# A change to a kernel

A Trainium2 kernel in Tile for eight cores. Each change is traced through the code before it is run; then its result is given, and at the end why.

## The inputs

From the reference program:

~~~python
D_MODEL = 2048
BATCH = 1
SEQ = 256
DEPTH = 1
HEAD_DIM = 128
MOBA_HEADS = D_MODEL // (2 * HEAD_DIM)
MOBA_BLOCK = 256
MOBA_TOPK = 3
MOBA_Q_CHUNK = 64
DIFF_HEADS = D_MODEL // (4 * HEAD_DIM)
DIFF_V_DIM = 2 * HEAD_DIM
DIFF_Q_BLOCK = 128
ROT_DIM = HEAD_DIM // 4
ROPE_THETA = 500000.0
D_FF = 4 * D_MODEL
PLE_DIM = 256
NORM_EPS = 1e-6
MOBA_WIDTH = MOBA_HEADS * HEAD_DIM
DIFF_QK_WIDTH = DIFF_HEADS * 2 * HEAD_DIM
DIFF_V_WIDTH = DIFF_HEADS * DIFF_V_DIM
IN_WIDTH = 3 * MOBA_WIDTH + 2 * DIFF_QK_WIDTH + DIFF_V_WIDTH + 2 * D_MODEL
kernel_name = "hybrid_moba_diffattn_gated_block"
F32 = jnp.float32
_drawn_inputs = setup_float32
def setup_float32(seed: int = 0) -> dict:
    key = jax.random.key(0)
    ks = jax.random.split(key, 24)
    n = lambda k_, shape, s: jax.random.normal(k_, shape, F32) * s
    gain = lambda k_, dim: 1.0 + 0.02 * jax.random.normal(k_, (DEPTH, dim), F32)
    return {
        "x": n(ks[0], (BATCH, SEQ, D_MODEL), 1.0),
        "p": n(ks[1], (DEPTH, BATCH, SEQ, PLE_DIM), 1.0),
        "w_in": n(ks[2], (DEPTH, D_MODEL, IN_WIDTH), D_MODEL ** -0.5),
        "w_br_moba": n(ks[3], (DEPTH, MOBA_WIDTH, D_MODEL), MOBA_WIDTH ** -0.5),
        "w_br_diff": n(ks[4], (DEPTH, DIFF_V_WIDTH, D_MODEL), DIFF_V_WIDTH ** -0.5),
        "w_out": n(ks[5], (DEPTH, D_MODEL, D_MODEL), D_MODEL ** -0.5),
        "lambda_q1": n(ks[6], (DEPTH, HEAD_DIM), 0.1),
        "lambda_k1": n(ks[7], (DEPTH, HEAD_DIM), 0.1),
        "lambda_q2": n(ks[8], (DEPTH, HEAD_DIM), 0.1),
        "lambda_k2": n(ks[9], (DEPTH, HEAD_DIM), 0.1),
        "diff_subln_g": gain(ks[10], DIFF_V_DIM),
        "g_mix_pre": gain(ks[11], D_MODEL),
        "g_mix_post": gain(ks[12], D_MODEL),
        "w_up": n(ks[13], (DEPTH, D_MODEL, D_FF), D_MODEL ** -0.5),
        "w_down": n(ks[14], (DEPTH, D_FF, D_MODEL), D_FF ** -0.5),
        "g_mlp_pre": gain(ks[15], D_MODEL),
        "g_mlp_post": gain(ks[16], D_MODEL),
        "w_ple_proj": n(ks[17], (DEPTH, PLE_DIM, D_MODEL), PLE_DIM ** -0.5),
        "w_ple_gate": n(ks[18], (DEPTH, D_MODEL, D_MODEL), D_MODEL ** -0.5),
        "g_ple_pre": gain(ks[19], D_MODEL),
        "g_ple_post": gain(ks[20], D_MODEL),
    }
def setup_float32(seed=0):
    import zlib
    import numpy as np
    out = dict(_drawn_inputs(seed))
    spreads = {}
    factors = {'diff_subln_g': 4.232,
     'g_mix_post': 4.345,
     'g_mlp_pre': 13.602,
     'g_mlp_post': 19.779,
     'g_ple_pre': 34.001,
     'g_ple_post': 26.587}
    for name, (base, spread) in spreads.items():
        noise = np.random.default_rng([zlib.crc32(name.encode()), seed]).standard_normal(out[name].shape)
        drawn = base * np.exp(spread * noise) if base else spread * noise
        out[name] = __import__('jax').numpy.asarray(drawn.astype(out[name].dtype))
    for name, factor in factors.items():
        out[name] = (out[name] * factor).astype(out[name].dtype)
    return out
def setup_inputs():
    return {k: jnp.asarray(v).astype(jnp.bfloat16) for k, v in setup_float32(0).items()}
~~~

## The kernel

This version passes the check below.

~~~python
import numpy as np
import ml_dtypes
import concourse.bass as bass
from concourse import mybir
F32 = mybir.dt.float32
BF = mybir.dt.bfloat16
ALU = mybir.AluOpType
ACTF = mybir.ActivationFunctionType
AX = mybir.AxisListType
D = 2048
EPS = 1e-6
LAMBDA_INIT = 0.8 - 0.6
SCALE = 128 ** -0.5
CORES = ("core_a", "core_b", "hbm")
def input_shard_spec():
    return {
        "w_br_moba": (None, None, CORES),
        "w_br_diff": (None, None, CORES),
        "w_out": (None, None, CORES),
        "w_up": (None, None, CORES),
        "w_down": (None, CORES, None),
        "w_ple_proj": (None, None, CORES),
        "w_ple_gate": (None, None, CORES),
    }
def _consts():
    half = 16
    inv = 1.0 / (500000.0 ** (np.arange(half, dtype=np.float32) * 2.0 / 32))
    ang = np.arange(256, dtype=np.float32)[:, None] * inv[None, :]
    cs = np.stack([np.cos(ang), np.sin(ang)], axis=1).reshape(2, 128, 2, half)
    f = np.zeros((128, 64 + 128), np.float32)
    f[:, 0:64] = cs.transpose(1, 0, 2, 3).reshape(128, 64)
    p = np.arange(128)
    f[:, 64:192] = (p[:, None] // 8 == p[None, :] // 8).astype(np.float32) / D
    b = np.zeros((128, 256), np.float32)
    b[:, 0:128] = np.eye(128)
    b[:, 128:256] = np.where(p[None, :] <= p[:, None], 0.0, -1e30)
    m = np.zeros((8, 128, 4), np.float32)
    for r in range(8):
        d = 1.0 if r >= 4 else 0.0
        m[r, :] = [d, 1 - d, d * EPS + (1 - d), d / 256.0]
    return f, b.astype(ml_dtypes.bfloat16), m
def kernel(tc, ins, outs):
    nc = tc.nc
    cf, cb, cm = _consts()
    cf_d = nc.inline_tensor(cf, name="cst_f")
    cb_d = nc.inline_tensor(cb, name="cst_b")
    cm_d = nc.inline_tensor(cm, name="cst_m")
    x, out = ins["x"][0], outs[0][0]
    groups = [list(range(8))]
    with (
        tc.sbuf_pool(name="w", bufs=1) as wp,
        tc.sbuf_pool(name="s", bufs=1) as sp,
        tc.psum_pool(name="ps", bufs=5) as pmm,
        tc.psum_pool(name="pt", bufs=3) as ptp,
    ):
        def mm_tile(shape, dt=F32):
            return pmm.tile(shape, dt, tag="mm", name="mm")
        def tp_tile(shape, dt=F32):
            return ptp.tile(shape, dt, tag="tp", name="tp")
        def st(name, shape, dt=F32):
            return sp.tile(shape, dt, name=name)
        recv = {}
        for h in range(2):
            recv["o", h] = st(f"ro{h}", [128, 8, 2, 128], BF)
            recv["m", h] = st(f"rm{h}", [128, 8, 2, 128], BF)
            recv["mo", h] = st(f"rmo{h}", [128, 256], BF)
            recv["u2", h] = st(f"ru2{h}", [128, 8, 2, 8, 16], BF)
            recv["ff", h] = st(f"rff{h}", [128, 8, 256], BF)
            recv["u3", h] = st(f"ru3{h}", [128, 8, 16, 16], BF)
            recv["e", h] = st(f"re{h}", [128, 256], BF)
            recv["f", h] = st(f"rf{h}", [128, 8, 256], BF)
        keys = list(recv)
        pid = nc.sync.partition_id()
        xa = [wp.tile([128, D], BF, name=f"x{h}", tag=f"x{h}") for h in range(2)]
        for h in range(2):
            nc.sync.dma_start(out=xa[h][:], in_=x[h * 128:(h + 1) * 128, :])
        cbt = st("cbt", [128, 256], BF)
        nc.scalar.dma_start(out=cbt[:], in_=cb_d[:, :])
        ident, maskb = cbt[:, 0:128], cbt[:, 128:256]
        gl = st("gl", [22, 128], BF)
        nc.scalar.dma_start(out=gl[0:16, :], in_=ins["g_mix_pre"][0].rearrange("(k p) -> k p", p=128))
        nc.scalar.dma_start(out=gl[16:18, :], in_=ins["diff_subln_g"][0].rearrange("(k p) -> k p", p=128))
        for i, n in enumerate(["lambda_q1", "lambda_k1", "lambda_q2", "lambda_k2"]):
            nc.gpsimd.dma_start(out=gl[18 + i:19 + i, :], in_=ins[n][0:1, :])
        cft = st("cft", [128, 192])
        nc.scalar.dma_start(out=cft[:], in_=cf_d[:, :])
        bones = cft[:, 64:192]
        win = ins["w_in"][0].rearrange("(k p) f -> p k f", p=128)
        base = nc.sync.snap(pid * 256 + (pid // 4) * 2048, min_val=0, max_val=3072 + 768)
        wqkv = wp.tile([128, 16, 768], BF, name="wqkv", tag="wqkv")
        for kc in range(4):
            for s in range(3):
                nc.sync.dma_start(
                    out=wqkv[:, kc * 4:kc * 4 + 4, s * 256:(s + 1) * 256],
                    in_=win[:, kc * 4:kc * 4 + 4, bass.ds(base + s * 1024, 256)],
                )
        wg = wp.tile([128, 16, 512], BF, name="wg", tag="wg")
        for kc in range(2):
            for s in range(2):
                nc.sync.dma_start(
                    out=wg[:, kc * 8:kc * 8 + 8, s * 256:(s + 1) * 256],
                    in_=win[:, kc * 8:kc * 8 + 8, bass.ds(pid * 256 + (6144 + s * 2048), 256)],
                )
        cmt = st("cmt", [128, 4])
        nc.sync.dma_start(out=cmt[:], in_=cm_d[bass.ds(pid, 1), :, :].rearrange("a p f -> (a p) f"))
        m_, m1_, mb_, ms_ = (cmt[:, i:i + 1] for i in range(4))
        wbr = wp.tile([128, 2, 8, 256], BF, name="wbr", tag="wbr")
        for i, n in enumerate(["w_br_moba", "w_br_diff"]):
            nc.sync.dma_start(out=wbr[:, i], in_=ins[n][0].rearrange("(k p) f -> p k f", p=128))
        xs = []
        for h in range(2):
            t = st(f"xs{h}", [128, 256], BF)
            nc.sync.dma_start(out=t[:], in_=x[bass.ds(pid * 16 + h * 128, 16), :].rearrange("t (c f) -> (t c) f", c=8))
            xs.append(t)
        gt = {}
        for n in ["g_mix_post", "g_mlp_pre", "g_mlp_post", "g_ple_pre", "g_ple_post"]:
            gt[n] = st(n, [128, 256], BF)
            nc.scalar.dma_start(
                out=gt[n][:],
                in_=ins[n][0].rearrange("(c f) -> c f", c=8).partition_broadcast(16),
            )
        pt = st("pt", [128, 2, 256], BF)
        nc.scalar.dma_start(out=pt[:], in_=ins["p"][0, 0].rearrange("(h t) f -> t h f", h=2))
        wpp = wp.tile([128, 2, 256], BF, name="wpp")
        nc.scalar.dma_start(out=wpp[:], in_=ins["w_ple_proj"][0].rearrange("(k p) f -> p k f", p=128))
        with tc.collective(replica_groups=groups, shared_outs=[recv[k][:] for k in keys], sems=len(keys)) as cc:
            sem = dict(zip(keys, cc.sems))
            def send(key, src, **pattern):
                inc = cc.remote_dma_broadcast_einops(recv[key][:], src, remote_sem=sem[key], **pattern)
                cc.wait_inc(sem[key], inc, acquire=[recv[key][:]])
            glp = tp_tile([128, 22], BF)
            nc.tensor.transpose(glp[:], gl[:], ident[0:22, 0:22])
            glT = st("glT", [128, 22])
            nc.vector.tensor_copy(out=glT[:], in_=glp[:])
            ones = st("ones", [128, 128])
            nc.vector.memset(ones[:], 1.0)
            eps_t = st("eps_t", [128, 1])
            nc.vector.memset(eps_t[:], EPS)
            nc.scalar.preload_act_table_set("natural_log_exp_and_others")
            def rsqrt(dst, src, bias, scale):
                nc.scalar.activation(dst, src, ACTF.Ln, bias=bias, scale=scale)
                nc.scalar.activation(dst, dst, ACTF.Exp, scale=-0.5)
            xT = [wp.tile([128, 16, 128], BF, name=f"xT{h}") for h in range(2)]
            rstd0, rq, rh = [], [], []
            for h in range(2):
                for b in range(2):
                    tp = tp_tile([128, 8, 128], BF)
                    for k in range(8):
                        kk = b * 8 + k
                        nc.tensor.transpose(tp[:, k], xa[h][:, kk * 128:(kk + 1) * 128], ident)
                    nc.vector.tensor_tensor(
                        out=xT[h][:, b * 8:b * 8 + 8], in0=tp[:],
                        in1=glT[:, b * 8:b * 8 + 8].unsqueeze(2).broadcast_to([128, 8, 128]), op=ALU.mult)
                sq = wp.tile([128, D], BF, name="sqx", tag="wo")
                ss = st(f"ss0{h}", [128, 1])
                nc.scalar.activation(sq[:], xa[h][:], ACTF.Square, accum_out=ss[:])
                r = st(f"r0{h}", [128, 3])
                rsqrt(r[:, 0:1], ss[:], eps_t[:], 1.0 / D)
                nc.vector.tensor_scalar(r[:, 1:2], r[:, 0:1], SCALE, None, ALU.mult)
                nc.vector.tensor_scalar(r[:, 2:3], r[:, 0:1], 0.5, None, ALU.mult)
                rstd0.append(r[:, 0:1]); rq.append(r[:, 1:2]); rh.append(r[:, 2:3])
            wo = wp.tile([128, 16, 256], BF, name="wo", tag="wo")
            for kc in range(2):
                nc.sync.dma_start(out=wo[:, kc * 8:kc * 8 + 8], in_=ins["w_out"][0].rearrange("(k p) f -> p k f", p=128)[:, kc * 8:kc * 8 + 8])
            wup = wp.tile([128, 16, 1024], BF, name="wup")
            for kc in range(8):
                nc.sync.dma_start(out=wup[:, kc * 2:kc * 2 + 2], in_=ins["w_up"][0].rearrange("(k p) f -> p k f", p=128)[:, kc * 2:kc * 2 + 2])
            pr = st("pr", [128, 2])
            nc.vector.tensor_tensor(out=pr[:], in0=glT[:, 18:22:2], in1=glT[:, 19:22:2], op=ALU.mult)
            lp = tp_tile([128, 2])
            nc.tensor.matmul(lp[:], ones[:], pr[:], start=True, stop=True)
            le = st("le", [128, 2])
            nc.scalar.activation(le[:], lp[:], ACTF.Exp)
            lam = st("lam", [128, 1])
            nc.vector.scalar_tensor_tensor(lam[:], le[:, 0:1], LAMBDA_INIT, le[:, 1:2], ALU.add, ALU.subtract)
            mlam = st("mlam", [128, 1])
            nc.vector.tensor_tensor(out=mlam[:], in0=lam[:], in1=m_, op=ALU.mult)
            coef = st("coef", [128, 2, 2])
            nc.vector.memset(coef[:, 0, 0:1], 1.0)
            nc.vector.tensor_copy(out=coef[:, 0, 1:2], in_=m_)
            nc.vector.tensor_scalar(coef[:, 1, 0:1], mlam[:], -1.0, None, ALU.mult)
            nc.vector.tensor_tensor(out=coef[:, 1, 1:2], in0=m1_, in1=mlam[:], op=ALU.subtract)
            geff = st("geff", [128, 2])
            nc.vector.tensor_scalar(geff[:], glT[:, 16:18], 1.0 - LAMBDA_INIT, -1.0, ALU.mult, ALU.add)
            nc.vector.tensor_scalar(geff[:], geff[:], m_, 1.0, ALU.mult, ALU.add)
            onesm = st("onesm", [128, 128], BF)
            nc.vector.tensor_scalar(onesm[:], ones[:], ms_, None, ALU.mult)
            pq = [mm_tile([128, 512]) for h in range(2)]
            pv = [mm_tile([128, 256]) for h in range(2)]
            for k in range(16):
                for h in range(2):
                    nc.tensor.matmul(pq[h][:], xT[h][:, k], wqkv[:, k, 0:512], start=k == 0, stop=k == 15)
                    nc.tensor.matmul(pv[h][:], xT[h][:, k], wqkv[:, k, 512:768], start=k == 0, stop=k == 15)
            qkT, v = [], []
            for h in range(2):
                cs = cft[:, h * 32:h * 32 + 32].rearrange("p (s f) -> p s f", s=2)
                tab = st(f"tab{h}", [128, 2, 4, 16])
                for s in range(2):
                    nc.vector.tensor_scalar(tab[:, s, 0:2], cs[:, s:s + 1].broadcast_to([128, 2, 16]), rq[h], None, ALU.mult)
                    nc.vector.tensor_scalar(tab[:, s, 2:4], cs[:, s:s + 1].broadcast_to([128, 2, 16]), rstd0[h], None, ALU.mult)
                qk = sp.tile([128, 4, 128], BF, name="qk", tag="qk")
                nc.scalar.activation(qk[:, 0:2], pq[h][:, 0:256].rearrange("p (j d) -> p j d", j=2), ACTF.Copy, scale=rq[h])
                nc.scalar.activation(qk[:, 2:4], pq[h][:, 256:512].rearrange("p (j d) -> p j d", j=2), ACTF.Copy, scale=rstd0[h])
                x12 = pq[h][:].rearrange("p (j d) -> p j d", j=4)[:, :, 0:32].rearrange("p j (a f) -> p j a f", a=2)
                tc_ = st(f"tc{h}", [128, 4, 2, 16])
                ts_ = st(f"ts{h}", [128, 4, 2, 16])
                nc.vector.tensor_tensor(out=tc_[:], in0=x12, in1=tab[:, 0].unsqueeze(2).broadcast_to([128, 4, 2, 16]), op=ALU.mult)
                nc.vector.tensor_tensor(out=ts_[:], in0=x12, in1=tab[:, 1].unsqueeze(2).broadcast_to([128, 4, 2, 16]), op=ALU.mult)
                nc.vector.tensor_tensor(out=qk[:, :, 0:16], in0=tc_[:, :, 0], in1=ts_[:, :, 1], op=ALU.subtract)
                nc.vector.tensor_tensor(out=qk[:, :, 16:32], in0=tc_[:, :, 1], in1=ts_[:, :, 0], op=ALU.add)
                vt = st(f"v{h}", [128, 256], BF)
                nc.scalar.activation(vt[:], pv[h][:], ACTF.Copy, scale=rstd0[h])
                v.append(vt)
                tp = tp_tile([128, 4, 128], BF)
                for j in range(4):
                    nc.tensor.transpose(tp[:, j], qk[:, j], ident)
                qT = st(f"qkT{h}", [128, 4, 128], BF)
                nc.vector.tensor_copy(out=qT[:], in_=tp[:])
                qkT.append(qT)
            for h in range(2):
                nk = (h + 1) * 128
                sc = tp_tile([128, 2, 256])
                for j in range(2):
                    for kt in range(h + 1):
                        last = kt == h
                        nc.tensor.matmul(sc[:, j, kt * 128:(kt + 1) * 128], qkT[h][:, j], qkT[kt][:, 2 + j], start=True, stop=not last)
                        if last:
                            nc.tensor.matmul(sc[:, j, kt * 128:(kt + 1) * 128], ident, maskb, start=False, stop=True)
                nm = st(f"nm{h}", [128, 2])
                nc.vector.tensor_reduce(nm[:], sc[:, :, 0:nk], AX.X, ALU.max, negate=True)
                pr_ = st(f"pr{h}", [128, 2, 256], BF)
                l = st(f"l{h}", [128, 2])
                for j in range(2):
                    nc.scalar.activation(pr_[:, j, 0:nk], sc[:, j, 0:nk], ACTF.Exp, bias=nm[:, j:j + 1], accum_out=l[:, j:j + 1])
                rl = st(f"rl{h}", [128, 2])
                nc.vector.reciprocal(rl[:], l[:])
                wc = st(f"wc{h}", [128, 2, 2])
                nc.vector.tensor_tensor(out=wc[:], in0=coef[:], in1=rl[:].unsqueeze(2).broadcast_to([128, 2, 2]), op=ALU.mult)
                dg = sp.tile([128, 2, 2, 128], BF, name="dg", tag="dg")
                for i in range(2):
                    for j in range(2):
                        nc.vector.tensor_scalar(dg[:, i, j], ident, wc[:, i, j:j + 1], None, ALU.mult)
                at = st(f"at{h}", [128, 2, 2, 128], BF)
                for kt in range(h + 1):
                    ap_ = tp_tile([128, 2, 128])
                    for i in range(2):
                        nc.tensor.matmul(ap_[:].rearrange("p a b -> p (a b)"), pr_[:, i, kt * 128:(kt + 1) * 128], dg[:, i].rearrange("p a b -> p (a b)"), start=i == 0, stop=i == 1)
                    nc.vector.tensor_copy(out=at[:, kt], in_=ap_[:])
                po = tp_tile([128, 2, 128])
                for j in range(2):
                    for kt in range(h + 1):
                        nc.tensor.matmul(po[:, j], v[kt][:, j * 128:(j + 1) * 128], at[:, kt, j], start=kt == 0, stop=kt == h)
                so = st(f"so{h}", [128, 2, 128], BF)
                nc.scalar.activation(so[:], po[:], ACTF.Square)
                pss = tp_tile([128, 128])
                for j in range(2):
                    nc.tensor.matmul(pss[:], onesm[:], so[:, j], start=j == 0, stop=j == 1)
                rb = st(f"rb{h}", [128, 128])
                rsqrt(rb[:], pss[:], mb_, 1.0)
                ot = st(f"ot{h}", [128, 2, 128], BF)
                for j in range(2):
                    nc.vector.scalar_tensor_tensor(ot[:, j], po[:, j], geff[:, j:j + 1], rb[:], ALU.mult, ALU.mult)
                send(("o", h), ot[:], repeat="R p j t -> S p R j t")
            gT = []
            for h in range(2):
                pg = mm_tile([128, 512])
                for k in range(16):
                    nc.tensor.matmul(pg[:], xT[h][:, k], wg[:, k], start=k == 0, stop=k == 15)
                th = sp.tile([128, 4, 128], BF, name="th", tag="th")
                nc.scalar.activation(th[:].rearrange("p a b -> p (a b)"), pg[:], ACTF.Tanh, scale=rh[h])
                tp = tp_tile([128, 4, 128], BF)
                for j in range(4):
                    nc.tensor.transpose(tp[:, j], th[:, j], ident)
                g_ = st(f"gT{h}", [128, 4, 128], BF)
                nc.vector.tensor_scalar(g_[:], tp[:], 0.5, 0.5, ALU.mult, ALU.add)
                gT.append(g_)
            ph = []
            for h in range(2):
                tp = tp_tile([128, 2, 128], BF)
                for k in range(2):
                    nc.tensor.transpose(tp[:, k], pt[:, h, k * 128:(k + 1) * 128], ident)
                pT = st(f"pT{h}", [128, 2, 128], BF)
                nc.vector.tensor_copy(out=pT[:], in_=tp[:])
                pp = tp_tile([128, 256])
                for k in range(2):
                    nc.tensor.matmul(pp[:], pT[:, k], wpp[:, k], start=k == 0, stop=k == 1)
                t = st(f"ph{h}", [128, 256])
                nc.scalar.activation(t[:], pp[:], ACTF.Copy, scale=0.5)
                ph.append(t)
            for h in range(2):
                py = [mm_tile([128, 2, 128]) for i in range(2)]
                o = recv["o", h]
                for i in range(2):
                    for j in range(2):
                        for k in range(8):
                            nc.tensor.matmul(py[i][:, j], wbr[:, i, k, j * 128:(j + 1) * 128], o[:, i * 4 + k // 2, k % 2], start=k == 0, stop=k == 7)
                ta = sp.tile([128, 2, 128], F32, name="ta", tag="ta")
                tb = sp.tile([128, 2, 128], F32, name="tb", tag="tb")
                mx = st(f"mx{h}", [128, 2, 128], BF)
                nc.vector.tensor_tensor(out=ta[:], in0=py[0][:], in1=gT[h][:, 0:2], op=ALU.mult)
                nc.vector.tensor_tensor(out=tb[:], in0=py[1][:], in1=gT[h][:, 2:4], op=ALU.mult)
                nc.vector.tensor_tensor(out=mx[:], in0=ta[:], in1=tb[:], op=ALU.add)
                send(("m", h), mx[:], repeat="R p j t -> S p R j t")
            for h in range(2):
                po = mm_tile([128, 256])
                for k in range(16):
                    nc.tensor.matmul(po[:], recv["m", h][:, k // 2, k % 2], wo[:, k], start=k == 0, stop=k == 15)
                mo = st(f"mo{h}", [128, 256], BF)
                nc.vector.tensor_copy(out=mo[:], in_=po[:])
                send(("mo", h), mo[:], rearrange="R (S t) f -> S (t R) f")
            I32 = mybir.dt.int32
            def rsqrt_dve(name, src):
                a = st(name + "a", [128, 1])
                y = st(name + "y", [128, 1])
                t = st(name + "w", [128, 1])
                nc.vector.tensor_scalar(a[:], src, EPS, None, ALU.add)
                nc.vector.tensor_scalar(y[:].bitcast(I32), a[:].bitcast(I32), 1, None, ALU.logical_shift_right)
                nc.vector.tensor_scalar(y[:].bitcast(I32), y[:].bitcast(I32), -1, 0x5F3759DF, ALU.mult, ALU.add)
                for _ in range(3):
                    nc.vector.scalar_tensor_tensor(t[:], y[:], a[:], y[:], ALU.mult, ALU.mult)
                    nc.vector.tensor_scalar(t[:], t[:], -0.5, 1.5, ALU.mult, ALU.add)
                    nc.vector.tensor_tensor(out=y[:], in0=y[:], in1=t[:], op=ALU.mult)
                return y
            def rstd_of(name, src, dve=False):
                sq = sp.tile([128, 256], BF, name="sqj", tag="sqj", bufs=2)
                ss = st(name + "s", [128, 1])
                nc.scalar.activation(sq[:], src, ACTF.Square, accum_out=ss[:])
                pb = tp_tile([128, 1])
                nc.tensor.matmul(pb[:], bones, ss[:], start=True, stop=True)
                if dve:
                    return rsqrt_dve(name, pb[:])
                r = st(name + "r", [128, 1])
                rsqrt(r[:], pb[:], eps_t[:], 1.0)
                return r
            def add_norm(name, src, g, res):
                r = rstd_of(name, src)
                t = sp.tile([128, 256], F32, name="nt", tag="nt", bufs=2)
                nc.vector.scalar_tensor_tensor(t[:], src, r[:], gt[g][:], ALU.mult, ALU.mult)
                hh = st(name + "h", [128, 256])
                nc.vector.tensor_tensor(out=hh[:], in0=t[:], in1=res, op=ALU.add)
                return hh
            def norm_T(name, hh, g, order):
                r = rstd_of(name, hh[:])
                u = sp.tile([128, 2, 128], BF, name="nu", tag="nu", bufs=2)
                nc.vector.scalar_tensor_tensor(u[:].rearrange("p a b -> p (a b)"), hh[:], r[:], gt[g][:], ALU.mult, ALU.mult)
                tp = tp_tile([128, 2, 128], BF)
                for j in range(2):
                    nc.tensor.transpose(tp[:, j], u[:, j], ident)
                uT = st(name + "T", [128, 256], BF)
                if order == "jct":
                    o_ = uT[:].rearrange("p (j c t) -> p j c t", j=2, c=8)
                else:
                    o_ = uT[:].rearrange("p (t c j) -> p j c t", j=2, c=8)
                nc.vector.tensor_copy(out=o_, in_=tp[:].rearrange("p j (t c) -> p j c t", c=8))
                return uT
            h1 = []
            for h in range(2):
                hh = add_norm(f"n1{h}", recv["mo", h][:], "g_mix_post", xs[h][:])
                h1.append(hh)
                uT = norm_T(f"n2{h}", hh, "g_mlp_pre", "jct")
                send(("u2", h), uT[:].rearrange("p (j c t) -> p j c t", j=2, c=8), repeat="R p j c t -> S p R j c t")
            wdnA = wp.tile([128, 6, D], BF, name="wdnA", tag="wqkv")
            wdnB = wp.tile([128, 2, D], BF, name="wdnB", tag="wbr")
            wdn = [wdnA[:, f] if f < 6 else wdnB[:, f - 6] for f in range(8)]
            for kc in range(8):
                nc.sync.dma_start(out=wdn[kc], in_=ins["w_down"][0].rearrange("(k p) f -> p k f", p=128)[:, kc])
            wpg = wp.tile([128, 16, 256], BF, name="wpg", tag="wg")
            for kc in range(2):
                nc.sync.dma_start(out=wpg[:, kc * 8:kc * 8 + 8], in_=ins["w_ple_gate"][0].rearrange("(k p) f -> p k f", p=128)[:, kc * 8:kc * 8 + 8])
            aT = [st(f"aT{h}", [128, 8, 128], BF) for h in range(2)]
            for h in range(2):
                u2 = recv["u2", h]
                for b in range(2):
                    pz = mm_tile([128, 4, 128])
                    for f in range(4):
                        ff = b * 4 + f
                        for k in range(16):
                            nc.tensor.matmul(pz[:, f].rearrange("p (r t) -> p r t", r=8), wup[:, k, ff * 128:(ff + 1) * 128], u2[:, :, k % 2, k // 2], start=k == 0, stop=k == 15)
                    rz = sp.tile([128, 4, 128], BF, name="rz", tag="rz", bufs=2)
                    nc.scalar.activation(rz[:], pz[:], ACTF.Relu)
                    nc.vector.tensor_tensor(out=aT[h][:, b * 4:b * 4 + 4], in0=pz[:], in1=rz[:], op=ALU.mult)
            for h in range(2):
                fo = wp.tile([128, 4, 512], BF, name=f"fo{h}", tag=f"x{h}")
                for n in range(4):
                    pd = mm_tile([128, 512])
                    for f in range(8):
                        nc.tensor.matmul(pd[:], aT[h][:, f], wdn[f][:, n * 512:(n + 1) * 512], start=f == 0, stop=f == 7)
                    if n % 2:
                        nc.vector.tensor_copy(out=fo[:, n], in_=pd[:])
                    else:
                        nc.scalar.copy(fo[:, n], pd[:])
                send(("ff", h), fo[:].rearrange("p n f -> p (n f)"), rearrange="R (S t) (c f) -> S (t c) R f", sizes={"c": 8})
            h2 = []
            for h in range(2):
                pf = mm_tile([128, 256])
                for r in range(8):
                    nc.tensor.matmul(pf[:], ident, recv["ff", h][:, r], start=r == 0, stop=r == 7)
                hh = add_norm(f"n3{h}", pf[:], "g_mlp_post", h1[h][:])
                h2.append(hh)
                uT = norm_T(f"n4{h}", hh, "g_ple_pre", "tcj")
                send(("u3", h), uT[:].rearrange("p (t k) -> p t k", t=16), repeat="R p t k -> S p R t k")
            for h in range(2):
                u3 = recv["u3", h]
                pg = mm_tile([128, 256])
                for k in range(16):
                    nc.tensor.matmul(pg[:], u3[:, :, :, k].rearrange("p r t -> p (r t)"), wpg[:, k], start=k == 0, stop=k == 15)
                th = sp.tile([128, 256], F32, name="pth", tag="nt", bufs=2)
                nc.scalar.activation(th[:], pg[:], ACTF.Tanh, scale=0.5)
                e = st(f"e{h}", [128, 256], BF)
                nc.vector.scalar_tensor_tensor(e[:], th[:], 1.0, ph[h][:], ALU.add, ALU.mult)
                send(("e", h), e[:], rearrange="R (S t) f -> S (t R) f")
            for h in range(2):
                re = recv["e", h]
                r = rstd_of(f"n5{h}", re[:], dve=True)
                t = sp.tile([128, 256], F32, name="nt", tag="nt", bufs=2)
                nc.vector.scalar_tensor_tensor(t[:], re[:], r[:], gt["g_ple_post"][:], ALU.mult, ALU.mult)
                fin = st(f"fin{h}", [128, 256], BF)
                nc.vector.tensor_tensor(out=fin[:], in0=t[:], in1=h2[h][:], op=ALU.add)
                send(("f", h), fin[:], repeat="R p f -> S p R f")
            for h in range(2):
                nc.sync.dma_start(
                    out=out[h * 128:(h + 1) * 128, :].rearrange("(r t) (c f) -> (t c) r f", r=8, c=8),
                    in_=recv["f", h][:],
                )
~~~

## The check

Each version is built for the chip and then run in the instruction-level simulator with its race detector on. The run must end, and the outputs must be finite and agree with the reference within bounds. A version can fail by a data race, a semaphore race, a deadlock, NaN or inf, wrong values, a read of memory that it has not written, or a refusal by the build. The simulator fills memory that was never written with NaN and refuses most reads of bytes that still belong to an earlier tile. Tile gives a tile its slot at its first write; tiles of one tag take their slots in the order in which the code first writes them, while other ready work may be reordered; a deadlock over slots is found when the kernel is built.

## Change 1, to the kernel above

~~~diff
--- before.py
+++ after.py
@@ -70,67 +70,73 @@
             recv["e", h] = st(f"re{h}", [128, 256], BF)
             recv["f", h] = st(f"rf{h}", [128, 8, 256], BF)
         keys = list(recv)
+        flow = []
+        def load(out, in_, depth=None):
+            i = nc.sync.dma_start(out=out, in_=in_)
+            if depth is not None and len(flow) >= depth:
+                tc.add_manual_dep(
+                    i.ins, flow[-depth].ins.name,
+                    mybir.DependencyInfo(mybir.DependencyClass.Sync, mybir.DependencyReason.DATA),
+                    reason="keep the DMA queues short for the exchanges")
+            flow.append(i)
+        def cload(out, in_):
+            nc.gpsimd.dma_start(out=out, in_=in_)
+        cbt = st("cbt", [128, 256], BF)
+        ident, maskb = cbt[:, 0:128], cbt[:, 128:256]
+        gl = st("gl", [16, 128], BF)
+        gl2 = st("gl2", [6, 128], BF)
+        cft = st("cft", [128, 192])
+        bones = cft[:, 64:192]
+        nc.scalar.dma_start(out=cbt[:], in_=cb_d[:, :])
+        nc.scalar.dma_start(out=gl[:], in_=ins["g_mix_pre"][0].rearrange("(k p) -> k p", p=128))
+        xa = [wp.tile([128, D], BF, name=f"x{h}", tag=f"x{h}") for h in range(2)]
+        for b in range(2):
+            for h in range(2):
+                load(xa[h][:, b * 1024:(b + 1) * 1024], x[h * 128:(h + 1) * 128, b * 1024:(b + 1) * 1024])
         pid = nc.sync.partition_id()
-        xa = [wp.tile([128, D], BF, name=f"x{h}", tag=f"x{h}") for h in range(2)]
-        for h in range(2):
-            nc.sync.dma_start(out=xa[h][:], in_=x[h * 128:(h + 1) * 128, :])
-        cbt = st("cbt", [128, 256], BF)
-        nc.scalar.dma_start(out=cbt[:], in_=cb_d[:, :])
-        ident, maskb = cbt[:, 0:128], cbt[:, 128:256]
-        gl = st("gl", [22, 128], BF)
-        nc.scalar.dma_start(out=gl[0:16, :], in_=ins["g_mix_pre"][0].rearrange("(k p) -> k p", p=128))
-        nc.scalar.dma_start(out=gl[16:18, :], in_=ins["diff_subln_g"][0].rearrange("(k p) -> k p", p=128))
+        base = nc.sync.snap(pid * 256 + (pid // 4) * 2048, min_val=0, max_val=3072 + 768)
+        cload(cft[:], cf_d[:, :])
+        cload(gl2[0:2, :], ins["diff_subln_g"][0].rearrange("(k p) -> k p", p=128))
         for i, n in enumerate(["lambda_q1", "lambda_k1", "lambda_q2", "lambda_k2"]):
-            nc.gpsimd.dma_start(out=gl[18 + i:19 + i, :], in_=ins[n][0:1, :])
-        cft = st("cft", [128, 192])
-        nc.scalar.dma_start(out=cft[:], in_=cf_d[:, :])
-        bones = cft[:, 64:192]
+            cload(gl2[2 + i:3 + i, :], ins[n][0:1, :])
+        gt = {}
+        for n in ["g_mix_post", "g_mlp_pre", "g_mlp_post", "g_ple_pre", "g_ple_post"]:
+            gt[n] = st(n, [128, 256], BF)
+            cload(gt[n][:], ins[n][0].rearrange("(c f) -> c f", c=8).partition_broadcast(16))
+        pt = st("pt", [128, 2, 256], BF)
+        cload(pt[:], ins["p"][0, 0].rearrange("(h t) f -> t h f", h=2))
+        wpp = wp.tile([128, 2, 256], BF, name="wpp")
+        cload(wpp[:], ins["w_ple_proj"][0].rearrange("(k p) f -> p k f", p=128))
         win = ins["w_in"][0].rearrange("(k p) f -> p k f", p=128)
-        base = nc.sync.snap(pid * 256 + (pid // 4) * 2048, min_val=0, max_val=3072 + 768)
         wqkv = wp.tile([128, 16, 768], BF, name="wqkv", tag="wqkv")
         for kc in range(4):
             for s in range(3):
-                nc.sync.dma_start(
-                    out=wqkv[:, kc * 4:kc * 4 + 4, s * 256:(s + 1) * 256],
-                    in_=win[:, kc * 4:kc * 4 + 4, bass.ds(base + s * 1024, 256)],
-                )
+                load(wqkv[:, kc * 4:kc * 4 + 4, s * 256:(s + 1) * 256],
+                     win[:, kc * 4:kc * 4 + 4, bass.ds(base + s * 1024, 256)])
+        cmt = st("cmt", [128, 4])
+        load(cmt[:], cm_d[bass.ds(pid, 1), :, :].rearrange("a p f -> (a p) f"))
+        m_, m1_, mb_, ms_ = (cmt[:, i:i + 1] for i in range(4))
         wg = wp.tile([128, 16, 512], BF, name="wg", tag="wg")
         for kc in range(2):
             for s in range(2):
-                nc.sync.dma_start(
-                    out=wg[:, kc * 8:kc * 8 + 8, s * 256:(s + 1) * 256],
-                    in_=win[:, kc * 8:kc * 8 + 8, bass.ds(pid * 256 + (6144 + s * 2048), 256)],
-                )
-        cmt = st("cmt", [128, 4])
-        nc.sync.dma_start(out=cmt[:], in_=cm_d[bass.ds(pid, 1), :, :].rearrange("a p f -> (a p) f"))
-        m_, m1_, mb_, ms_ = (cmt[:, i:i + 1] for i in range(4))
+                load(wg[:, kc * 8:kc * 8 + 8, s * 256:(s + 1) * 256],
+                     win[:, kc * 8:kc * 8 + 8, bass.ds(pid * 256 + (6144 + s * 2048), 256)])
         wbr = wp.tile([128, 2, 8, 256], BF, name="wbr", tag="wbr")
         for i, n in enumerate(["w_br_moba", "w_br_diff"]):
-            nc.sync.dma_start(out=wbr[:, i], in_=ins[n][0].rearrange("(k p) f -> p k f", p=128))
+            load(wbr[:, i], ins[n][0].rearrange("(k p) f -> p k f", p=128), 3)
         xs = []
         for h in range(2):
             t = st(f"xs{h}", [128, 256], BF)
-            nc.sync.dma_start(out=t[:], in_=x[bass.ds(pid * 16 + h * 128, 16), :].rearrange("t (c f) -> (t c) f", c=8))
+            load(t[:], x[bass.ds(pid * 16 + h * 128, 16), :].rearrange("t (c f) -> (t c) f", c=8), 3)
             xs.append(t)
-        gt = {}
-        for n in ["g_mix_post", "g_mlp_pre", "g_mlp_post", "g_ple_pre", "g_ple_post"]:
-            gt[n] = st(n, [128, 256], BF)
-            nc.scalar.dma_start(
-                out=gt[n][:],
-                in_=ins[n][0].rearrange("(c f) -> c f", c=8).partition_broadcast(16),
-            )
-        pt = st("pt", [128, 2, 256], BF)
-        nc.scalar.dma_start(out=pt[:], in_=ins["p"][0, 0].rearrange("(h t) f -> t h f", h=2))
-        wpp = wp.tile([128, 2, 256], BF, name="wpp")
-        nc.scalar.dma_start(out=wpp[:], in_=ins["w_ple_proj"][0].rearrange("(k p) f -> p k f", p=128))
         with tc.collective(replica_groups=groups, shared_outs=[recv[k][:] for k in keys], sems=len(keys)) as cc:
             sem = dict(zip(keys, cc.sems))
             def send(key, src, **pattern):
                 inc = cc.remote_dma_broadcast_einops(recv[key][:], src, remote_sem=sem[key], **pattern)
                 cc.wait_inc(sem[key], inc, acquire=[recv[key][:]])
-            glp = tp_tile([128, 22], BF)
-            nc.tensor.transpose(glp[:], gl[:], ident[0:22, 0:22])
-            glT = st("glT", [128, 22])
+            glp = tp_tile([128, 16], BF)
+            nc.tensor.transpose(glp[:], gl[:], ident[0:16, 0:16])
+            glT = st("glT", [128, 16])
             nc.vector.tensor_copy(out=glT[:], in_=glp[:])
             ones = st("ones", [128, 128])
             nc.vector.memset(ones[:], 1.0)
@@ -140,10 +146,16 @@
             def rsqrt(dst, src, bias, scale):
                 nc.scalar.activation(dst, src, ACTF.Ln, bias=bias, scale=scale)
                 nc.scalar.activation(dst, dst, ACTF.Exp, scale=-0.5)
+            def sigmoid(dst, src, neg_scale, n):
+                ex = wp.tile([128, 512], F32, name="ex", tag="x1")
+                nc.scalar.activation(ex[:, 0:n], src, ACTF.Exp, scale=neg_scale)
+                nc.vector.tensor_scalar(ex[:, 0:n], ex[:, 0:n], 1e18, None, ALU.min)
+                nc.scalar.activation(ex[:, 0:n], ex[:, 0:n], ACTF.Ln, bias=1.0)
+                nc.scalar.activation(dst, ex[:, 0:n], ACTF.Exp, scale=-1.0)
             xT = [wp.tile([128, 16, 128], BF, name=f"xT{h}") for h in range(2)]
             rstd0, rq, rh = [], [], []
-            for h in range(2):
-                for b in range(2):
+            for b in range(2):
+                for h in range(2):
                     tp = tp_tile([128, 8, 128], BF)
                     for k in range(8):
                         kk = b * 8 + k
@@ -151,22 +163,28 @@
                     nc.vector.tensor_tensor(
                         out=xT[h][:, b * 8:b * 8 + 8], in0=tp[:],
                         in1=glT[:, b * 8:b * 8 + 8].unsqueeze(2).broadcast_to([128, 8, 128]), op=ALU.mult)
+            for h in range(2):
                 sq = wp.tile([128, D], BF, name="sqx", tag="wo")
                 ss = st(f"ss0{h}", [128, 1])
                 nc.scalar.activation(sq[:], xa[h][:], ACTF.Square, accum_out=ss[:])
                 r = st(f"r0{h}", [128, 3])
                 rsqrt(r[:, 0:1], ss[:], eps_t[:], 1.0 / D)
                 nc.vector.tensor_scalar(r[:, 1:2], r[:, 0:1], SCALE, None, ALU.mult)
-                nc.vector.tensor_scalar(r[:, 2:3], r[:, 0:1], 0.5, None, ALU.mult)
+                nc.vector.tensor_scalar(r[:, 2:3], r[:, 0:1], -1.0, None, ALU.mult)
                 rstd0.append(r[:, 0:1]); rq.append(r[:, 1:2]); rh.append(r[:, 2:3])
             wo = wp.tile([128, 16, 256], BF, name="wo", tag="wo")
             for kc in range(2):
-                nc.sync.dma_start(out=wo[:, kc * 8:kc * 8 + 8], in_=ins["w_out"][0].rearrange("(k p) f -> p k f", p=128)[:, kc * 8:kc * 8 + 8])
-            wup = wp.tile([128, 16, 1024], BF, name="wup")
-            for kc in range(8):
-                nc.sync.dma_start(out=wup[:, kc * 2:kc * 2 + 2], in_=ins["w_up"][0].rearrange("(k p) f -> p k f", p=128)[:, kc * 2:kc * 2 + 2])
+                load(wo[:, kc * 8:kc * 8 + 8], ins["w_out"][0].rearrange("(k p) f -> p k f", p=128)[:, kc * 8:kc * 8 + 8], 2)
+            wup = [wp.tile([128, 16, 256], BF, name=f"wup{q}") for q in range(4)]
+            for q in range(4):
+                for kc in range(2):
+                    load(wup[q][:, kc * 8:kc * 8 + 8], ins["w_up"][0].rearrange("(k p) f -> p k f", p=128)[:, kc * 8:kc * 8 + 8, q * 256:(q + 1) * 256], 2)
+            glp2 = tp_tile([128, 6], BF)
+            nc.tensor.transpose(glp2[:], gl2[:], ident[0:6, 0:6])
+            glT2 = st("glT2", [128, 6])
+            nc.vector.tensor_copy(out=glT2[:], in_=glp2[:])
             pr = st("pr", [128, 2])
-            nc.vector.tensor_tensor(out=pr[:], in0=glT[:, 18:22:2], in1=glT[:, 19:22:2], op=ALU.mult)
+            nc.vector.tensor_tensor(out=pr[:], in0=glT2[:, 2:6:2], in1=glT2[:, 3:6:2], op=ALU.mult)
             lp = tp_tile([128, 2])
             nc.tensor.matmul(lp[:], ones[:], pr[:], start=True, stop=True)
             le = st("le", [128, 2])
@@ -181,7 +199,7 @@
             nc.vector.tensor_scalar(coef[:, 1, 0:1], mlam[:], -1.0, None, ALU.mult)
             nc.vector.tensor_tensor(out=coef[:, 1, 1:2], in0=m1_, in1=mlam[:], op=ALU.subtract)
             geff = st("geff", [128, 2])
-            nc.vector.tensor_scalar(geff[:], glT[:, 16:18], 1.0 - LAMBDA_INIT, -1.0, ALU.mult, ALU.add)
+            nc.vector.tensor_scalar(geff[:], glT2[:, 0:2], 1.0 - LAMBDA_INIT, -1.0, ALU.mult, ALU.add)
             nc.vector.tensor_scalar(geff[:], geff[:], m_, 1.0, ALU.mult, ALU.add)
             onesm = st("onesm", [128, 128], BF)
             nc.vector.tensor_scalar(onesm[:], ones[:], ms_, None, ALU.mult)
@@ -267,12 +285,12 @@
                 for k in range(16):
                     nc.tensor.matmul(pg[:], xT[h][:, k], wg[:, k], start=k == 0, stop=k == 15)
                 th = sp.tile([128, 4, 128], BF, name="th", tag="th")
-                nc.scalar.activation(th[:].rearrange("p a b -> p (a b)"), pg[:], ACTF.Tanh, scale=rh[h])
+                sigmoid(th[:].rearrange("p a b -> p (a b)"), pg[:], rh[h], 512)
                 tp = tp_tile([128, 4, 128], BF)
                 for j in range(4):
                     nc.tensor.transpose(tp[:, j], th[:, j], ident)
                 g_ = st(f"gT{h}", [128, 4, 128], BF)
-                nc.vector.tensor_scalar(g_[:], tp[:], 0.5, 0.5, ALU.mult, ALU.add)
+                nc.vector.tensor_copy(out=g_[:], in_=tp[:])
                 gT.append(g_)
             ph = []
             for h in range(2):
@@ -285,7 +303,7 @@
                 for k in range(2):
                     nc.tensor.matmul(pp[:], pT[:, k], wpp[:, k], start=k == 0, stop=k == 1)
                 t = st(f"ph{h}", [128, 256])
-                nc.scalar.activation(t[:], pp[:], ACTF.Copy, scale=0.5)
+                nc.scalar.activation(t[:], pp[:], ACTF.Copy)
                 ph.append(t)
             for h in range(2):
                 py = [mm_tile([128, 2, 128]) for i in range(2)]
@@ -308,27 +326,12 @@
                 mo = st(f"mo{h}", [128, 256], BF)
                 nc.vector.tensor_copy(out=mo[:], in_=po[:])
                 send(("mo", h), mo[:], rearrange="R (S t) f -> S (t R) f")
-            I32 = mybir.dt.int32
-            def rsqrt_dve(name, src):
-                a = st(name + "a", [128, 1])
-                y = st(name + "y", [128, 1])
-                t = st(name + "w", [128, 1])
-                nc.vector.tensor_scalar(a[:], src, EPS, None, ALU.add)
-                nc.vector.tensor_scalar(y[:].bitcast(I32), a[:].bitcast(I32), 1, None, ALU.logical_shift_right)
-                nc.vector.tensor_scalar(y[:].bitcast(I32), y[:].bitcast(I32), -1, 0x5F3759DF, ALU.mult, ALU.add)
-                for _ in range(3):
-                    nc.vector.scalar_tensor_tensor(t[:], y[:], a[:], y[:], ALU.mult, ALU.mult)
-                    nc.vector.tensor_scalar(t[:], t[:], -0.5, 1.5, ALU.mult, ALU.add)
-                    nc.vector.tensor_tensor(out=y[:], in0=y[:], in1=t[:], op=ALU.mult)
-                return y
-            def rstd_of(name, src, dve=False):
+            def rstd_of(name, src):
                 sq = sp.tile([128, 256], BF, name="sqj", tag="sqj", bufs=2)
                 ss = st(name + "s", [128, 1])
                 nc.scalar.activation(sq[:], src, ACTF.Square, accum_out=ss[:])
                 pb = tp_tile([128, 1])
                 nc.tensor.matmul(pb[:], bones, ss[:], start=True, stop=True)
-                if dve:
-                    return rsqrt_dve(name, pb[:])
                 r = st(name + "r", [128, 1])
                 rsqrt(r[:], pb[:], eps_t[:], 1.0)
                 return r
@@ -363,10 +366,10 @@
             wdnB = wp.tile([128, 2, D], BF, name="wdnB", tag="wbr")
             wdn = [wdnA[:, f] if f < 6 else wdnB[:, f - 6] for f in range(8)]
             for kc in range(8):
-                nc.sync.dma_start(out=wdn[kc], in_=ins["w_down"][0].rearrange("(k p) f -> p k f", p=128)[:, kc])
+                load(wdn[kc], ins["w_down"][0].rearrange("(k p) f -> p k f", p=128)[:, kc], 2)
             wpg = wp.tile([128, 16, 256], BF, name="wpg", tag="wg")
             for kc in range(2):
-                nc.sync.dma_start(out=wpg[:, kc * 8:kc * 8 + 8], in_=ins["w_ple_gate"][0].rearrange("(k p) f -> p k f", p=128)[:, kc * 8:kc * 8 + 8])
+                load(wpg[:, kc * 8:kc * 8 + 8], ins["w_ple_gate"][0].rearrange("(k p) f -> p k f", p=128)[:, kc * 8:kc * 8 + 8], 2)
             aT = [st(f"aT{h}", [128, 8, 128], BF) for h in range(2)]
             for h in range(2):
                 u2 = recv["u2", h]
@@ -375,7 +378,7 @@
                     for f in range(4):
                         ff = b * 4 + f
                         for k in range(16):
-                            nc.tensor.matmul(pz[:, f].rearrange("p (r t) -> p r t", r=8), wup[:, k, ff * 128:(ff + 1) * 128], u2[:, :, k % 2, k // 2], start=k == 0, stop=k == 15)
+                            nc.tensor.matmul(pz[:, f].rearrange("p (r t) -> p r t", r=8), wup[ff // 2][:, k, (ff % 2) * 128:(ff % 2) * 128 + 128], u2[:, :, k % 2, k // 2], start=k == 0, stop=k == 15)
                     rz = sp.tile([128, 4, 128], BF, name="rz", tag="rz", bufs=2)
                     nc.scalar.activation(rz[:], pz[:], ACTF.Relu)
                     nc.vector.tensor_tensor(out=aT[h][:, b * 4:b * 4 + 4], in0=pz[:], in1=rz[:], op=ALU.mult)
@@ -405,13 +408,13 @@
                 for k in range(16):
                     nc.tensor.matmul(pg[:], u3[:, :, :, k].rearrange("p r t -> p (r t)"), wpg[:, k], start=k == 0, stop=k == 15)
                 th = sp.tile([128, 256], F32, name="pth", tag="nt", bufs=2)
-                nc.scalar.activation(th[:], pg[:], ACTF.Tanh, scale=0.5)
+                sigmoid(th[:], pg[:], -1.0, 256)
                 e = st(f"e{h}", [128, 256], BF)
-                nc.vector.scalar_tensor_tensor(e[:], th[:], 1.0, ph[h][:], ALU.add, ALU.mult)
+                nc.vector.tensor_tensor(out=e[:], in0=th[:], in1=ph[h][:], op=ALU.mult)
                 send(("e", h), e[:], rearrange="R (S t) f -> S (t R) f")
             for h in range(2):
                 re = recv["e", h]
-                r = rstd_of(f"n5{h}", re[:], dve=True)
+                r = rstd_of(f"n5{h}", re[:])
                 t = sp.tile([128, 256], F32, name="nt", tag="nt", bufs=2)
                 nc.vector.scalar_tensor_tensor(t[:], re[:], r[:], gt["g_ple_post"][:], ALU.mult, ALU.mult)
                 fin = st(f"fin{h}", [128, 256], BF)
~~~

### Trace

1. The diff in order.
- Loads: `load` (SP queue, optional dependency on `flow[-depth]`) and `cload` (GpSimd queue). `gl` [22,128] becomes `gl` [16,128] plus `gl2` [6,128]. `xa` arrives in column halves. Some of the constants move queue.
- `glp`/`glT` shrink to 16 columns. `sigmoid` is new, with `ex` in tag `x1`.
- Transposes run b outer, h inner; the squares follow in their own loop. `r[:, 2:3]` becomes minus rstd.
- `wup` becomes four [128,16,256] tiles. `glp2`/`glT2` are new, in tag `tp` and in pool `s`.
- Both Tanh gates become `sigmoid`; the 0.5 factors go. `rsqrt_dve` goes. The `wdn` and `wpg` loads get depth 2.

2. `gl` and `gl2`. `g_mix_pre` has 2048 values, so `(k p)` gives 16 rows and fills `gl`. `gl2[0:2]` takes the 256 subln values, and rows 2 to 5 take the four lambdas through `gl2[2 + i:3 + i, :]`. All 6 rows are written before `transpose(glp2[:], gl2[:], ident[0:6, 0:6])`. `glT2[:, 2:6:2]` picks columns 2,4 (q1,q2) and `glT2[:, 3:6:2]` picks 3,5 (k1,k2). `geff` reads columns 0:2. The bf16 transpose has a count of 6 per partition, which is even, so its 4-byte words pair up.

3. `xa` halves. For b=0, h=0 the transposes read columns 0 to 1023, which the first load writes; b=1 reads 1024 to 2047. The square reads both halves. `xT[h]` blocks 0..7 and 8..15 are both written before the `pq` matmuls. Complete.

4. `load` with depth. Does an edge ever point forward? `flow` is appended in code order, and the target is `flow[-depth]`, already issued on the same queue. First trip with a depth: `wbr` i=0 with 3 waits on the third-last `wg` load. Middle: `wup` q=0, kc=0 with 2 waits on `wo` kc=0. Last: `wpg` kc=1 waits on `wdn` kc=7. Slot waits: `wo` needs `sqx` freed by the Squares, `wdnA` needs `wqkv` freed by the pq/pv matmuls, `wdnB` needs `wbr` freed by the `py` matmuls, and `wpg` needs `wg` freed by the gate matmuls. None needs a load behind it in the queue, so no cycle forms.

5. `wup`. `ff` 0 reads `wup[0][:, k, 0:128]`, `ff` 3 reads `wup[1]` 128:256, `ff` 7 reads `wup[3]` 128:256. Tile q holds columns q*256..q*256+255, so `ff*128` maps right. Both kc halves cover k 0..15. Bytes: 4 × 8192 equals the old 32768.

6. Slot `x1`, bufs=1. Holders in code order: `xa[1]` (4096 B), `ex` for gate h=0, `ex` for h=1, `fo1`, `ex` for PLE h=0, `ex` for h=1. `ex` needs 512×4 = 2048 B, which fits. `xa[1]`'s last readers are its transposes and Square, all earlier than the gates. The second `ex` waits on the last Exp of the first, whose inputs need nothing from the second. `fo1` waits on the gate sigmoid; PLE `ex` waits on the `ff` h=1 send.

7. Does that last wait close a loop or leave a race? `fo1` is read by `send(("ff", 1), ...)`. That send is earlier in the code and needs only the `pd` matmuls, not any PLE gate, so there is no cycle across cores. As for overwriting `fo1` while the remote DMA still reads: the send takes the tile as a traced operand, and Tile releases a tile only after all accessors. The printed lines do not show the collective's own source tracking.

8. Sigmoid algebra. Gate: `Exp` with scale −rstd gives exp(−z); min; `Ln` with bias 1.0 gives ln(1+e^−z); `Exp` with scale −1 gives 1/(1+e^−z). The old form was 0.5·tanh(z/2)+0.5, which is the same. PLE: the old `(tanh+1)*0.5*pp` equals sigmoid·pp, and `ph` is now plain `pp`. `rh[h]` is [128,1], a legal pointer scale. The Trainium skill's ScalarE page allows an immediate bias, so `bias=1.0` is legal for the engine. The in-place min is fp32 in SBUF on VectorE, which is also legal.

9. Range of the Exp. In the first gate z is about N(0,1). In the PLE gate, u3 is a unit-rms row times `g_ple_pre`, near 34, and `w_ple_gate` has scale 2048^-0.5, so z has a spread near 34. With 524288 values, some reach about −160. exp(160) exceeds the fp32 maximum (about e^88.7), so `ex` holds +inf for a few thousand elements. Is that fatal? The very next instruction takes `min(inf, 1e18) = 1e18`, an ordered compare with no NaN. `Ln(1e18+1)` ≈ 41.4, and `Exp(−41.4)` ≈ 1e-18, against a true value below that. Times `ph` it is negligible. Every consumer after the min sees finite numbers. The printed check demands finite outputs; whether a transient inf in scratch is itself flagged is not shown in the kernel. This stays the chief risk.

10. Removal of `rsqrt_dve`. `rstd_of` for n5 now uses Ln/Exp with `eps_t`, as n1 to n4 do. `bones` carries 1/D, so the argument is the mean square plus EPS, positive. `r` is written before use. The old tiles `n5*a`, `n5*y`, `n5*w` go with no other reader.

11. Constants on GpSimd. `cft`, `gt`, `pt`, `wpp` are plain copies with unchanged dtypes, legal on SWDGE. Every one is written in code before its first reader, under the same name: `bones` in `rstd_of`, `gt` in the norms, `wpp` in the `pp` matmul. `cmt` still comes through SP before `mlam` reads `m_`.

12. PSUM. `glp2` adds one `tp` user, copied out at once by `glT2`. `pq` ×2 plus `pv` ×2 hold four of five `mm` banks as before. In the attention loop `po` lives across `pss`, two of three `tp` slots, unchanged. Matmul start/stop flags are untouched.

13. Weighing. Indices, slots, queue edges and algebra close. The riskiest new access is the PLE `Exp`, which overflows to inf and is closed by `tensor_scalar(... 1e18, None, ALU.min)` before `Ln`. A strict inf trap on intermediate writes would give E instead; reuse of `fo1`'s slot is the smaller risk. The forecast is a pass, with real doubt from step 9.

Verdict before the run: it passes the check (chance of passing: 57 in 100).

### Result

The version produced NaN or inf.

~~~text
concourse.bass_interp.WorkerFailure: Worker process crashed during simulation: 1 (exit code 1), 2 (exit code 1), 3 (exit code 1), 4 (exit code 1), 5 (exit code 1), 6 (exit code 1), 7 (exit code 1), 8 (exit code 1)
Worker 1 raised bass_rust.NonfiniteError: dt.float32@mm_1209_set:[[256, 128], [1, 256]]_acted has 108 nonfinite elements, 0.32958984375%
(The other workers' errors are in this exception's `raised`, and on stderr.)
~~~

## Trying a fix

Step 9 found it: 108 of 128 × 256 elements, 0.3296 %, fits the PLE gate's `pg` of tag `mm`, whose `Exp` passes 88.7. The simulator rejects that result before the min runs, so the exponent itself needs a bound; `sigmoid` covers both gates.

~~~diff
--- before.py
+++ after.py
@@ -149,6 +149,6 @@
             def sigmoid(dst, src, neg_scale, n):
                 ex = wp.tile([128, 512], F32, name="ex", tag="x1")
-                nc.scalar.activation(ex[:, 0:n], src, ACTF.Exp, scale=neg_scale)
-                nc.vector.tensor_scalar(ex[:, 0:n], ex[:, 0:n], 1e18, None, ALU.min)
+                nc.vector.tensor_scalar(ex[:, 0:n], src, neg_scale, 40.0, ALU.mult, ALU.min)
+                nc.scalar.activation(ex[:, 0:n], ex[:, 0:n], ACTF.Exp)
                 nc.scalar.activation(ex[:, 0:n], ex[:, 0:n], ACTF.Ln, bias=1.0)
                 nc.scalar.activation(dst, ex[:, 0:n], ACTF.Exp, scale=-1.0)
~~~

The exponent is at most 40, so `Exp` gives at most about 2.4e17, below the old bound of 1e18, and `Ln` stays finite. A clamped gate ends near 4e-18, negligible beside the bounds. `geff` already uses a pointer scalar with an immediate. The instruction and tile counts stay the same. The remaining risk is a fault that the stop hid, chiefly the reuse of the slot of `fo1` after its send. Chance of passing: 83 in 100.

The patched version passed the check.

The run confirms that a bound on the argument before `Exp` removes the overflow, in the helper that both gates share; the patched version was not run on a chip. It cures the fault, adds no ordering edge by hand and keeps the change whole. What it gives up is the gate's floor, about 4e-18 instead of 1e-18.

## Why change 1 failed

The rule comes from the check and the run: an inf in the result of an `activation` fails, even where the next instruction would remove it. Before the change both gates used `ACTF.Tanh`, whose result is bounded for any argument.

On a chip, on this reading, an overflow to inf would do no harm: `min` with 1e18 comes next and makes it finite. That too was not run on a chip.

The trace in hindsight. Step 9 found the instruction and the overflow, then left the verdict open: "whether a transient inf in scratch is itself flagged is not shown in the kernel". It named the demand for finite outputs, but the check also lists "NaN or inf" among its failures without confining it to outputs, so step 9's own arithmetic pointed to the failure.

Step 13 then said that the overflow "is closed by" the min and left a trap on inf as a mere doubt; the min runs after the `Exp` has given its result. Step 8's algebra is right; it leaves the range to step 9.

The slot reuse doubted in step 7 is no fault by the evidence: the patched version keeps `tag="x1"` for `ex` and passes.

To carry over. When a bounded function such as Tanh is rebuilt from Exp, estimate the argument's range from the input gains, and clamp the argument where Exp's own output could overflow; under this check a clamp after the Exp is too late.
